# A change to a kernel

A Trainium2 kernel in Tile for eight cores. Each change is traced through the code before it is run; then its result is given, and at the end why.

## The inputs

From the reference program:

~~~python
D_MODEL = 2048
BATCH = 1
SEQ = 512
DEPTH = 1
HEAD_DIM = 64
A_Q_HEADS = 16
A_KV_HEADS = 4
A_GROUP = A_Q_HEADS // A_KV_HEADS
WINDOW = 128
B_HEADS = 16
BLOCK = 128
D_FF = ((8 * D_MODEL // 3 + 255) // 256) * 256
EPS = 1e-6
A_Q_W = A_Q_HEADS * HEAD_DIM
A_KV_W = A_KV_HEADS * HEAD_DIM
B_W = B_HEADS * HEAD_DIM
IN_SPLITS = (A_Q_W, A_KV_W, A_KV_W, B_W, B_W, B_W, D_MODEL, D_MODEL)
IN_WIDTH = sum(IN_SPLITS)
IN_OFFSETS = tuple(int(o) for o in np.cumsum(IN_SPLITS)[:-1])
kernel_name = "hybrid_swa_sink_stickbreaking_gated"
_drawn_inputs = setup_float32
def setup_float32(seed: int = 0) -> dict:
    key = jax.random.key(0)
    ks = jax.random.split(key, 12)
    f32 = jnp.float32
    def w(k, shape, fan_in):
        return jax.random.normal(k, shape, f32) * (fan_in ** -0.5)
    def gain(k, shape):
        return 1.0 + 0.02 * jax.random.normal(k, shape, f32)
    return {
        "x": jax.random.normal(ks[0], (BATCH, SEQ, D_MODEL), f32),
        "norm_mix_g": gain(ks[1], (DEPTH, D_MODEL)),
        "w_in": w(ks[2], (DEPTH, D_MODEL, IN_WIDTH), D_MODEL),
        "sink_logits": 0.5 * jax.random.normal(ks[3], (DEPTH, A_Q_HEADS), f32),
        "w_branch_a": w(ks[4], (DEPTH, A_Q_W, D_MODEL), A_Q_W),
        "w_branch_b": w(ks[5], (DEPTH, B_W, D_MODEL), B_W),
        "w_out": w(ks[6], (DEPTH, D_MODEL, D_MODEL), D_MODEL),
        "norm_ffn_g": gain(ks[7], (DEPTH, D_MODEL)),
        "w_ffn_in": w(ks[8], (DEPTH, D_MODEL, 2 * D_FF), D_MODEL),
        "w_ffn_down": w(ks[9], (DEPTH, D_FF, D_MODEL), D_FF),
        "norm_final_g": gain(ks[10], (D_MODEL,)),
    }
def setup_float32(seed=0):
    import zlib
    import numpy as np
    out = dict(_drawn_inputs(seed))
    spreads = {}
    factors = {'norm_mix_g': 5.139, 'sink_logits': 16.011, 'norm_ffn_g': 4.046, 'norm_final_g': 8.205}
    for name, (base, spread) in spreads.items():
        noise = np.random.default_rng([zlib.crc32(name.encode()), seed]).standard_normal(out[name].shape)
        drawn = base * np.exp(spread * noise) if base else spread * noise
        out[name] = __import__('jax').numpy.asarray(drawn.astype(out[name].dtype))
    for name, factor in factors.items():
        out[name] = (out[name] * factor).astype(out[name].dtype)
    return out
def setup_inputs():
    return {k: jnp.asarray(v).astype(jnp.bfloat16) for k, v in setup_float32(0).items()}
~~~

## The kernel

This version passes the check below.

~~~python
import numpy as np
from concourse import bass, mybir
BF = mybir.dt.bfloat16
F16 = mybir.dt.float16
F32 = mybir.dt.float32
ACTF = mybir.ActivationFunctionType
ALU = mybir.AluOpType
AX = mybir.AxisListType
PSUM = bass.MemoryType.PSUM
EIGHT = ("core_a", "core_b", "hbm")
D = 2048
KT = 16
S = 512
CH = 256
NEG = -1.0e30
EPS = 1e-6
def input_shard_spec():
    return {
        "x": (None, None, EIGHT),
        "norm_mix_g": (None, EIGHT),
        "sink_logits": (None, EIGHT),
        "w_branch_a": (None, None, EIGHT),
        "w_branch_b": (None, None, EIGHT),
        "w_out": (None, None, EIGHT),
        "norm_ffn_g": (None, EIGHT),
        "w_ffn_down": (None, None, EIGHT),
        "norm_final_g": (EIGHT,),
    }
def _bias_table():
    q = np.arange(128)[:, None]
    k = np.arange(256)[None, :]
    dist = 128 + q - k
    valid = (dist >= 0) & (dist < 128)
    tab = np.empty((8, 128, 2, 256), np.float32)
    for c in range(8):
        for h in range(2):
            slope = 2.0 ** (-8.0 * (2 * c + h + 1) / 16)
            tab[c, :, h, :] = np.where(valid, -slope * dist, NEG)
    return tab.reshape(8 * 128, 512)
def kernel(tc, ins, outs):
    nc = tc.nc
    out = outs[0]
    G = [list(range(8))]
    import contextlib
    es = contextlib.ExitStack()
    with es:
        P = lambda name, **kw: es.enter_context(tc.tile_pool(name=name, **kw))
        cst = P("cst", bufs=1)
        wts = P("wts", bufs=1)
        big = P("big", bufs=1)
        reg = P("reg", bufs=1)
        mgp = P("mgp", bufs=1)
        wk = P("wk", bufs=2)
        ps_mm = P("ps_mm", bufs=2, space=PSUM)
        ps_z = P("ps_z", bufs=4, space=PSUM)
        ps_pt = P("ps_pt", bufs=1, space=PSUM)
        ps_o = P("ps_o", bufs=1, space=PSUM)
        es.enter_context(tc.manual_schedule())
        def ld(dst, src):
            nc.sync.dma_start(out=dst, in_=src)
        xown = cst.tile([128, 4, 256], BF, name="xown")
        xr = ins["x"][0].rearrange("(t p) c -> p t c", p=128)
        for i in range(2):
            ld(xown[:, 2 * i:2 * i + 2, :], xr[:, 2 * i:2 * i + 2, :])
        gmb = cst.tile([128, 2], BF, name="gmb")
        nc.scalar.dma_start(out=gmb[:], in_=ins["norm_mix_g"][0].rearrange("(t p) -> p t", p=128))
        apid = nc.scalar.partition_id()
        ahalf = apid // 2
        pid = nc.sync.partition_id()
        half_pid = pid // 2
        nc.scalar.preload_act_table_set("natural_log_exp_and_others")
        identb = cst.tile([128, 128], BF, name="identb")
        nc.gpsimd.memset(identb[:], 0.0)
        nc.gpsimd.affine_select(
            out=identb[:], in_=identb[:], compare_op=ALU.not_equal, fill=1.0, base=0,
            pattern=[[-1, 128]], channel_multiplier=1,
        )
        ones = cst.tile([128, 128], BF, name="ones")
        nc.vector.memset(ones[:], 1.0)
        nones = cst.tile([128, 128], F16, name="nones")
        nc.vector.memset(nones[:], -1.0)
        mhalf = cst.tile([128, 4], F32, name="mhalf")
        nc.vector.memset(mhalf[:], -0.5)
        qp = {b: cst.tile([128, S], F16, name=f"qp{b}") for b in "AB"}
        vA = cst.tile([128, 4, 64], BF, name="vA")
        vB = cst.tile([128, 4, 128], BF, name="vB")
        w_in = ins["w_in"][0]
        def wcols(c0, n):
            return w_in[:, bass.ds(c0, n)].rearrange("(k p) c -> p k c", p=128)
        wq = {}
        for nm, o, n in (("qB", 0, 128), ("kB", 4096, 128), ("v", 8192, 192), ("qA", 14336, 128)):
            wq[nm] = reg.tile([128, KT, n], BF, name="w" + nm, offset=o)
        wg = [reg.tile([128, KT, 256], BF, name=f"wg{b}", offset=22528 + 8192 * b) for b in range(2)]
        def ghalf(pid_, t):
            return w_in[:, bass.ds(pid_ * 256 + 4608, 256)].rearrange("(r t p) c -> t p r c", t=2, p=128)[t]
        nc.scalar.dma_start(out=wg[0][:, 0:KT:2, :], in_=ghalf(apid, 0))
        def warm(n):
            wm = ps_o.tile([128, 512], F32, name="o")
            for _ in range(n):
                nc.tensor.matmul(
                    wm[:], lhsT=ones[:], rhs=ones[:].unsqueeze(1).broadcast_to([128, 4, 128]), start=True, stop=True
                )
        XS = 2.0 ** -6
        gms = cst.tile([128, 2], F32, name="gms")
        nc.vector.tensor_scalar_mul(gms[:], gmb[:], XS)
        hm = {(t, c): cst.tile([128, CH], F16, name=f"hm{t}{c}") for t, c in ((0, 0), (0, 1), (1, 1))}
        hms = cst.tile([128, CH // 2 + 4], F32, name="hm10")
        hm[1, 0] = hms[:, 0:CH // 2].bitcast(F16)
        ssx = hms[:, CH // 2:CH // 2 + 4]
        hT = {
            (t, c): reg.tile([128, 8, CH], F16, name=f"hT{t}{c}", offset=38912 + 8192 * t + 4096 * c)
            for t, c in ((0, 0), (0, 1), (1, 1))
        }
        hTs = cst.tile([128, 8, CH // 2 + 4], F32, name="hT10")
        hT[1, 0] = hTs[:, :, 0:CH // 2].bitcast(F16)
        ssxa = hTs[:, :, CH // 2:CH // 2 + 4]
        warm(4)
        xps = {}
        for c in range(2):
            for t in range(2):
                tp = ps_z.tile([128, CH], BF, name="z")
                for o in range(2):
                    nc.tensor.transpose(
                        tp[:, o * 128:(o + 1) * 128], xown[:, 2 * c + o, t * 128:(t + 1) * 128], identb[:]
                    )
                xps[t, c] = tp
                if t == 0:
                    nc.vector.tensor_scalar_mul(hm[0, c][:], tp[:], gms[:, 0:1])
                    if c == 1:
                        nc.vector.memset(wg[0][:, 1, 0:2], 0.0)
                elif c == 0:
                    nc.scalar.activation(hm[1, 0], tp[:], ACTF.Copy, scale=gms[:, 1:2])
        warm(8)
        xT = cst.tile([128, 2, S], BF, name="xT")
        junk = wts.tile([128, 4, 256], BF, name="jx", offset=16384)
        for i in range(4):
            if i < 2:
                nc.scalar.activation(junk[:, i, :], xown[:, i, :], ACTF.Square, accum_out=ssx[:, i:i + 1])
            else:
                nc.vector.scalar_tensor_tensor(
                    out=junk[:, i, :], in0=xown[:, i, :], scalar=1.0, in1=xown[:, i, :],
                    op0=ALU.mult, op1=ALU.mult, accum_out=ssx[:, i:i + 1],
                )
        for t, c in xps:
            if t and c:
                nc.scalar.activation(hm[1, 1][:], xps[1, 1][:], ACTF.Copy, scale=gms[:, 1:2])
            nc.scalar.copy(xT[:, t, c * CH:(c + 1) * CH], xps[t, c][:])
        def bcast(dst, src, pat):
            sm = sems.pop(0)
            inc = cc.remote_dma_broadcast_einops(dst, src, remote_sem=sm, repeat=pat)
            cc.wait_inc(sm, inc, acquire=[dst])
        def hold(tile_):
            nc.gpsimd.memset(tile_, 0.0)
        shared = [hT[0, 0][:], hT[0, 1][:], hTs[:], hT[1, 1][:]]
        with tc.collective(replica_groups=G, shared_outs=shared, sems=4) as cc:
            sems = list(cc.sems)
            bcast(hT[0, 0][:], hm[0, 0][:], "R p f -> S p R f")
            bcast(hT[0, 1][:], hm[0, 1][:], "R p f -> S p R f")
            bcast(hTs[:], hms[:], "R p f -> S p R f")
            hold(wg[0][:, 9, 0:2])
            bcast(hT[1, 1][:], hm[1, 1][:], "R p f -> S p R f")
            hold(wq["qA"][:, 0, 0:2])
        ntri = cst.tile([128, 128], F16, name="ntri")
        nc.gpsimd.affine_select(
            out=ntri[:], in_=nones[:], compare_op=ALU.is_ge, fill=0.0, base=0,
            pattern=[[-1, 128]], channel_multiplier=1,
        )
        maskB = cst.tile([128, 128], BF, name="maskB")
        nc.gpsimd.memset(maskB[:], 0.0)
        nc.gpsimd.affine_select(
            out=maskB[:], in_=maskB[:], compare_op=ALU.is_gt, fill=NEG, base=0,
            pattern=[[1, 128]], channel_multiplier=-1,
        )
        ident16 = cst.tile([128, 128], F16, name="ident16")
        nc.vector.tensor_copy(ident16[:], identb[:])
        def wcols_t(c0, n, t):
            return w_in[:, bass.ds(c0, n)].rearrange("(r t p) c -> t p r c", t=2, p=128)[t]
        for i in range(2):
            ld(wg[0][:, 8 * i + 1:8 * i + 8:2, :], ghalf(pid, 1)[:, 4 * i:4 * i + 4])
        for t in range(2):
            ld(wq["qA"][:, t::2, :], wcols_t(pid * 128, 128, t))
        ld(wq["v"][:, :, 0:64], wcols((pid % 2) * 256 + half_pid * 64 + 1024, 64))
        for t in range(2):
            ld(wq["v"][:, t::2, 64:192], wcols_t(pid * 128 + 3584, 128, t))
        ld(wq["qB"][:], wcols(pid * 128 + 1536, 128))
        ld(wq["kB"][:], wcols(pid * 128 + 2560, 128))
        bias = cst.tile([128, 2, 256], F32, name="bias")
        btab = nc.inline_tensor(_bias_table(), name="btab")
        ld(bias[:], btab[bass.ds(pid * 128, 128), :].rearrange("p (h k) -> p h k", h=2))
        sink = cst.tile([128, 2], BF, name="sink")
        ld(sink[:], ins["sink_logits"][0].partition_broadcast(128))
        gff = cst.tile([128, 2], BF, name="gff")
        ld(gff[:], ins["norm_ffn_g"][0].rearrange("(t p) -> p t", p=128))
        gfin = cst.tile([128, 256], BF, name="gfin")
        ld(gfin[:], ins["norm_final_g"][:].partition_broadcast(128))
        negsink = cst.tile([128, 2, 2], F32, name="negsink")
        sinkf = cst.tile([128, 2, 2], F32, name="sinkf")
        gfff = cst.tile([128, 2], F32, name="gfff")
        xTg = cst.tile([128, 2, S], F32, name="xTg")
        inv4 = cst.tile([128, 4], F32, name="inv4")
        epsx = cst.tile([128, 1], F32, name="epsx")
        nc.vector.memset(epsx[:], EPS * XS * XS)
        invx = cst.tile([128, S], F32, name="invx")
        def rms_x():
            ms = wk.tile([128, 4], F32, name="ms")
            nc.vector.tensor_reduce(out=ms[:], in_=ssxa.rearrange("p r o -> p o r"), axis=AX.X, op=ALU.add)
            nc.scalar.activation(inv4[:], ms[:], ACTF.Ln, scale=XS * XS / D, bias=epsx[:])
            nc.scalar.activation(inv4[:], inv4[:], ACTF.Exp, scale=-0.5)
            inv_split(inv4, invhl)
        invhl = cst.tile([128, 2, 4], BF, name="invhl")
        def inv_split(inv, hl):
            nc.vector.tensor_copy(hl[:, 0], inv[:])
            nc.vector.tensor_tensor(out=hl[:, 1], in0=inv[:], in1=hl[:, 0], op=ALU.subtract)
        def inv_spread(hl, ib):
            for o in range(hl.shape[2]):
                for m in range(2):
                    nc.tensor.matmul(
                        ib[:, o * 128:(o + 1) * 128], lhsT=hl[:, m, o:o + 1].broadcast_to([128, 128]), rhs=identb[:],
                        start=m == 0, stop=m == 1,
                    )
        def rms_spread():
            ib = ps_z.tile([128, S], F32, name="z")
            inv_spread(invhl, ib)
            nc.scalar.copy(invx[:], ib[:])
        kT = {b: cst.tile([128, S], F16, name=f"kT{b}") for b in "AB"}
        KS = [(t, r) for t in range(2) for r in range(8)]
        def mm_kb(acc, w, col, lo, hi):
            for n in range(lo, hi):
                t, r = KS[n]
                for c in range(2):
                    nc.tensor.matmul(
                        acc[:, c * CH:(c + 1) * CH], lhsT=w[:, 2 * r + t, col:col + 128], rhs=hT[t, c][:, r, :],
                        start=n == 0 and c == 0, stop=n == KT - 1 and c == 1,
                    )
                yield 0.262
        def q_evac(b, acc):
            nc.vector.scalar_tensor_tensor(
                out=qp[b][:], in0=acc[:], scalar=0.125, in1=invx[:], op0=ALU.mult, op1=ALU.mult,
            )
        def run(it):
            for _ in it:
                pass
        OTm = {(b, c): cst.tile([128, CH], BF, name=f"OTm{b}{c}") for b in "AB" for c in range(2)}
        OT = {}
        for i, (b, c) in enumerate(OTm):
            OT[b, c] = big.tile([128, 8, CH], BF, name=f"OT{b}{c}", offset=i * 4096)
        sg = [cst.tile([128, 4, CH], F16, name=f"sg{c}") for c in range(2)]
        def filler():
            for t in range(2):
                acc = ps_mm.tile([128, S], F32, name="mm")
                yield from mm_kb(acc, wg[1], t * 128, 0, 16)
                g_evac(1, t, acc)
        kvm = cst.tile([128, 4, 64], F16, name="kvm")
        kvall = big.tile([128, 8, 4, 64], F16, name="kvall", offset=0)
        kdup = cst.tile([128, 4, 128], F16, name="kdup")
        def project_v():
            for i0 in range(2):
                va = ps_mm.tile([128, 2, 192], F32, name="mm")
                for t in range(2):
                    for o in range(2):
                        for r in range(8):
                            nc.tensor.matmul(
                                va[:, o, :], lhsT=hT[t, i0][:, r, o * 128:(o + 1) * 128], rhs=wq["v"][:, 2 * r + t, :],
                                start=t == o == r == 0, stop=t == 1 and o == 1 and r == 7,
                            )
                for o in range(2):
                    i = 2 * i0 + o
                    nc.scalar.activation(kvm[:, i, :], va[:, o, 0:64], ACTF.Copy, scale=inv4[:, i:i + 1])
                for o in range(2):
                    i = 2 * i0 + o
                    nc.vector.tensor_scalar_mul(vB[:, i, :], va[:, o, 64:192], inv4[:, i:i + 1])
        def k_pick():
            for d in range(2):
                nc.scalar.copy(
                    kdup[:, :, 64 * d:64 * d + 64], kvall[:, bass.ds(ahalf * 2, 1), :, :].rearrange("p o i z -> p (o i) z")
                )
        def v_pick():
            nc.scalar.copy(vA[:], kvall[:, bass.ds(ahalf * 2 + 1, 1), :, :].rearrange("p o i z -> p (o i) z"))
        def kA_tr():
            tp = ps_pt.tile([128, 4, 128], F16, name="pt")
            for i in range(4):
                nc.tensor.transpose(tp[:, i, :], kdup[:, i, :], ident16[:])
            nc.scalar.copy(kT["A"][:], tp[:].rearrange("p i t -> p (i t)"))
        def g_evac(b, t, acc):
            for c in range(2):
                nc.vector.tensor_tensor(
                    out=sg[c][:, 2 * b + t, :], in0=acc[:, c * CH:(c + 1) * CH], in1=invx[:, c * CH:(c + 1) * CH],
                    op=ALU.mult,
                )
        FL = filler()
        spent = [0.0]
        def fill(us):
            end = spent[0] + us
            while spent[0] < end:
                v = next(FL, None)
                if v is None:
                    return
                spent[0] += v
        accg = [ps_mm.tile([128, S], F32, name="mm") for _ in range(2)]
        def mm_quarter(m, t, c, rs=range(8)):
            for r in rs:
                nc.tensor.matmul(
                    accg[m][:, c * CH:(c + 1) * CH], lhsT=wg[0][:, 2 * r + t, m * 128:(m + 1) * 128],
                    rhs=hT[t, c][:, r, :], start=t == 0 and c == 0 and r == 0, stop=t == 1 and c == 1 and r == 7,
                )
        for c in range(2):
            for m in range(2):
                mm_quarter(m, 0, c)
        for rs in (range(4), range(4, 8)):
            for m in range(2):
                mm_quarter(m, 1, 0, rs)
        rms_x()
        for m in range(2):
            mm_quarter(m, 1, 1)
        rms_spread()
        for m in range(2):
            g_evac(0, m, accg[m])
        acc = ps_z.tile([128, S], F32, name="z")
        run(mm_kb(acc, wq["qA"], 0, 0, 16))
        q_evac("A", acc)
        project_v()
        with tc.collective(replica_groups=G, shared_outs=[kvall[:]], sems=1, stream="kv") as cc:
            sems = list(cc.sems)
            bcast(kvall[:], kvm[:], "R p i z -> S p R i z")
            hold(wg[1][:, 0, 0:2])
        ld(wg[1][:], wcols(pid * 256 + 6656, 256))
        wbr = [reg.tile([128, 8, 256], BF, name=f"wbr{b}", offset=55296 + 4096 * b) for b in range(2)]
        ld(wbr[0][:], ins["w_branch_a"][0].rearrange("(k p) c -> p k c", p=128))
        ld(wbr[1][:], ins["w_branch_b"][0].rearrange("(k p) c -> p k c", p=128))
        wo = reg.tile([128, KT, 256], BF, name="wo", offset=63488)
        ld(wo[:], ins["w_out"][0].rearrange("(k p) c -> p k c", p=128))
        wfa = wts.tile([128, KT, 2, 256], BF, name="wfa", offset=0)
        wfb = wts.tile([128, KT, 896], BF, name="wfb", offset=16384)
        w_ff = ins["w_ffn_in"][0]
        def fcols(c0, n):
            return w_ff[:, bass.ds(c0, n)].rearrange("(k p) c -> p k c", p=128)
        for g in range(2):
            ld(wfa[:, :, g, :], fcols(pid * 704 + 5632 * g, 256))
        nc.vector.tensor_scalar_mul(negsink[:], sink[:].unsqueeze(1).broadcast_to([128, 2, 2]), -1.0)
        nc.vector.tensor_copy(sinkf[:], sink[:].unsqueeze(1).broadcast_to([128, 2, 2]))
        nc.vector.tensor_copy(gfff[:], gff[:])
        for t in range(2):
            nc.vector.tensor_scalar_mul(xTg[:, t, :], xT[:, t, :], gfff[:, t:t + 1])
        GR = [[3, 2], [1], [0]]
        units = [(h, g) for g in range(3) for h in range(2)]
        zt, segs_of, sp_of, a_of = {}, {}, {}, {}
        for u in units:
            segs, w = [], 0
            for kb in GR[u[1]]:
                segs.append((kb, w))
                w += S - 128 * kb
            segs_of[u] = (segs, w)
        Lt = {}
        def b_mask(*gs):
            for g in gs:
                for h in range(2):
                    zt[h, g] = ps_z.tile([128, S], F32, name="z")
                    for kb, o in segs_of[h, g][0]:
                        nc.tensor.matmul(
                            zt[h, g][:, o:o + 128], lhsT=identb[:], rhs=maskB[:], start=o == 0, stop=kb == GR[g][-1]
                        )
        def b_z(*gs):
            for g in gs:
                for kb, o in segs_of[0, g][0]:
                    for h in range(2):
                        hr = slice(64 * h, 64 * h + 64)
                        nc.tensor.matmul(
                            zt[h, g][:, o:o + S - 128 * kb], lhsT=kT["B"][hr, kb * 128:(kb + 1) * 128],
                            rhs=qp["B"][hr, kb * 128:S], start=False, stop=True, skip_group_check=True,
                        )
                for h in range(2):
                    u = h, g
                    n, w = units.index(u) % 4, segs_of[u][1]
                    Lt[u] = big.tile([128, S], F32, name=f"L{n}", offset=8192 + 2048 * n)
                    nc.vector.tensor_scalar_min(Lt[u][:, 0:w], zt[u][:, 0:w], 30.0)
        def b_log(*us):
            for u in us:
                L, w = Lt[u], segs_of[u][1]
                nc.scalar.activation(L[:, 0:w], L[:, 0:w], ACTF.Exp)
            for u in us:
                L, w = Lt[u], segs_of[u][1]
                nc.scalar.activation(L[:, 0:w], L[:, 0:w], ACTF.Ln, bias=1.0)
        def b_sp(u):
            h, g = u
            segs, w = segs_of[u]
            sp = mgp.tile([128, S], F16, name=f"sp{h}{g}", offset=1024 * (3 * h + g))
            nc.vector.tensor_tensor(out=sp[:, 0:w], in0=zt[u][:, 0:w], in1=Lt[u][:, 0:w], op=ALU.max)
            for kb, o in segs:
                sp_of[h, kb] = (sp, o)
        def b_back(u):
            h, g = u
            segs, w = segs_of[u]
            z = zt[u]
            for kb, o in segs:
                sp, so = sp_of[h, kb]
                n = S - 128 * kb
                later = [k2 for k2 in range(kb + 1, 4)]
                end = kb == segs[-1][0]
                nc.tensor.matmul(
                    z[:, o:o + n], lhsT=ntri[:], rhs=sp[:, so:so + n], start=False, stop=end and not later,
                    skip_group_check=True,
                )
                for k2 in later:
                    s2, o2 = sp_of[h, k2]
                    n2 = S - 128 * k2
                    nc.tensor.matmul(
                        z[:, o + n - n2:o + n], lhsT=nones[:], rhs=s2[:, o2:o2 + n2], start=False,
                        stop=end and k2 == 3, skip_group_check=True,
                    )
            a = mgp.tile([128, S], BF, name=f"a{h}{g}", offset=1024 * (6 + 3 * h + g))
            nc.scalar.activation(a[:, 0:w], z[:, 0:w], ACTF.Exp)
            for kb, o in segs:
                a_of[h, kb] = (a, o)
        def b_out():
            ob = ps_o.tile([128, S], F32, name="o")
            seq = sorted(a_of, key=lambda t: (t[1], t[0]))
            for n, (h, kb) in enumerate(seq):
                a, o = a_of[h, kb]
                nc.tensor.matmul(
                    ob[64 * h:64 * h + 64, kb * 128:S], lhsT=vB[:, kb, h * 64:h * 64 + 64], rhs=a[:, o:o + S - 128 * kb],
                    start=n < 2, stop=n >= len(seq) - 2,
                )
            for c in range(2):
                nc.vector.tensor_copy(OTm["B", c][:], ob[:, c * CH:(c + 1) * CH])
        ast = {}
        def a_score(pr):
            scs = [ps_z.tile([128, 2, 256], F32, name="z") for _ in range(2)]
            for o in range(2):
                i = 2 * pr + o
                ks = 128 if i == 0 else 0
                for h in range(2):
                    hr = slice(64 * h, 64 * h + 64)
                    nc.tensor.matmul(
                        scs[h][:, o, ks:256], lhsT=qp["A"][hr, i * 128:i * 128 + 128],
                        rhs=kT["A"][hr, 128 * (i - 1) + ks:128 * (i + 1)], start=True, stop=True,
                    )
            for o in range(2):
                i = 2 * pr + o
                ks = 128 if i == 0 else 0
                sb = reg.tile([128, 2, 256], F32, name=f"sb{i}", offset=22528 + 2048 * i)
                for h in range(2):
                    nc.vector.tensor_tensor_reduce(
                        sb[:, h, ks:256], scs[h][:, o, ks:256], bias[:, h, ks:256], scale=-1.0,
                        scalar=negsink[:, 0, h:h + 1], op0=ALU.add, op1=ALU.min, accum_out=nm4[pr][:, o, h:h + 1],
                    )
                ast[i] = [ks, sb]
        nm4 = [cst.tile([128, 2, 2], F32, name=f"nm4{pr}") for pr in range(2)]
        es4 = [cst.tile([128, 2, 2], F32, name=f"es4{pr}") for pr in range(2)]
        l4 = [cst.tile([128, 2, 2], F32, name=f"l4{pr}") for pr in range(2)]
        def a_exp(pr):
            nm, es_, l = nm4[pr], es4[pr], l4[pr]
            nc.vector.tensor_tensor(out=es_[:], in0=sinkf[:], in1=nm[:], op=ALU.add)
            for o in range(2):
                i = 2 * pr + o
                ks, sb = ast[i]
                p = reg.tile([128, 2, 256], F16, name=f"p{i}", offset=14336 + 1024 * i)
                for h in range(2):
                    nc.scalar.activation(
                        p[:, h, ks:256], sb[:, h, ks:256], ACTF.Exp, scale=-1.0, bias=nm[:, o, h:h + 1],
                        accum_out=l[:, o, h:h + 1]
                    )
                ast[i] = [ks, p]
            nc.scalar.activation(es_[:], es_[:], ACTF.Exp)
        def a_norm(pr):
            es_, l = es4[pr], l4[pr]
            nc.vector.tensor_tensor(out=l[:], in0=l[:], in1=es_[:], op=ALU.add)
            nc.vector.reciprocal(l[:], l[:])
            for o in range(2):
                i = 2 * pr + o
                dg = reg.tile([128, 2, 128], F16, name=f"dg{i}", offset=20480 + 512 * i)
                for h in range(2):
                    (nc.gpsimd if o else nc.vector).tensor_scalar_mul(dg[:, h, :], ident16[:], l[:, o, h:h + 1])
                ast[i].append(dg)
        def a_tr(i):
            ks, p, dg = ast[i]
            pt_ps = ps_pt.tile([128, 2, 2, 128], F32, name="pt")
            b0 = ks // 128
            for h in range(2):
                for kb in range(b0, 2):
                    nc.tensor.matmul(
                        pt_ps[:, h, kb, :], lhsT=p[:, h, kb * 128:(kb + 1) * 128], rhs=dg[:, h, :], start=True, stop=True
                    )
            pt = wk.tile([128, 2, 2, 128], BF, name="ptsb")
            nc.scalar.copy(pt[:, :, b0:2, :], pt_ps[:, :, b0:2, :])
            ast[i] = pt
        def a_out(c):
            oa = ps_o.tile([128, 2, 128], F32, name="o")
            seq = [(o, h, kb) for o in range(2) for kb in range(2) for h in range(2) if c or o or kb]
            for n, (o, h, kb) in enumerate(seq):
                i = 2 * c + o
                first = kb == 0 or i == 0
                nc.tensor.matmul(
                    oa[64 * h:64 * h + 64, o, :], lhsT=vA[:, i - 1 + kb, :], rhs=ast[i][:, h, kb, :],
                    start=first, stop=kb == 1,
                )
            nc.vector.tensor_copy(OTm["A", c][:], oa[:].rearrange("p o q -> p (o q)"))
        u = units
        MGm = [[cst.tile([128, CH], BF, name=f"MGm{c}{t}") for t in range(2)] for c in range(2)]
        MG = [[mgp.tile([128, 8, CH], BF, name=f"MG{c}{t}", offset=8192 * c + 4096 * t) for t in range(2)] for c in range(2)]
        accq = ps_o.tile([128, S], F32, name="o")
        run(mm_kb(accq, wq["qB"], 0, 0, 14))
        k_pick()
        kA_tr()
        v_pick()
        run(mm_kb(accq, wq["qB"], 0, 14, 16))
        acck = ps_mm.tile([128, S], F32, name="mm")
        run(mm_kb(acck, wq["kB"], 0, 0, 1))
        a_score(0)
        a_exp(0)
        a_score(1)
        a_exp(1)
        a_norm(0)
        q_evac("B", accq)
        run(mm_kb(acck, wq["kB"], 0, 1, 14))
        b_mask(0, 1)
        run(mm_kb(acck, wq["kB"], 0, 14, 16))
        a_tr(0)
        nc.vector.tensor_tensor(out=kT["B"][:], in0=acck[:], in1=invx[:], op=ALU.mult)
        a_norm(1)
        fill(1.0)
        a_tr(1)
        b_z(0, 1)
        b_log((0, 0), (1, 0))
        a_out(0)
        with tc.collective(replica_groups=G, shared_outs=[OT["A", c][:] for c in range(2)], sems=2, stream="otA") as cc:
            sems = list(cc.sems)
            bcast(OT["A", 0][:], OTm["A", 0][:], "R p f -> S p R f")
            fill(0.6)
            a_tr(2)
            b_sp(u[0])
            b_sp(u[1])
            fill(1.2)
            a_tr(3)
            b_log(u[2])
            fill(0.3)
            b_back(u[0])
            b_back(u[1])
            a_out(1)
            bcast(OT["A", 1][:], OTm["A", 1][:], "R p f -> S p R f")
            hold(wfb[:, 0, 0:2])
            ld(wfb[:, 0:8, 0:448], fcols(pid * 704 + 256, 448)[:, 0:8])
        b_log(u[3])
        b_sp(u[2])
        fill(0.8)
        b_mask(2)
        b_z(2)
        b_sp(u[3])
        b_log(u[4], u[5])
        fill(0.8)
        b_back(u[2])
        fill(0.3)
        b_back(u[3])
        b_sp(u[4])
        b_sp(u[5])
        fill(0.8)
        b_back(u[4])
        b_back(u[5])
        fill(0.5)
        b_out()
        with tc.collective(replica_groups=G, shared_outs=[OT["B", c][:] for c in range(2)], sems=2, stream="otB") as cc:
            sems = list(cc.sems)
            for c in range(2):
                bcast(OT["B", c][:], OTm["B", c][:], "R p f -> S p R f")
            fill(1000)
            for c in range(2):
                for t in range(2):
                    nc.scalar.activation(sg[c][:, t::2, :], sg[c][:, t::2, :], ACTF.Sigmoid)
        shared = [m[:] for mm in MG for m in mm]
        with tc.collective(replica_groups=G, shared_outs=shared, sems=4, stream="mg") as cc:
            sems = list(cc.sems)
            def br_mm(acc, c, t, bi):
                for r in range(8):
                    nc.tensor.matmul(
                        acc[:, bi, :], lhsT=wbr[bi][:, r, t * 128:(t + 1) * 128], rhs=OT["AB"[bi], c][:, r, :],
                        start=r == 0, stop=r == 7,
                    )
            def br_merge(acc, c, t):
                m1 = wk.tile([128, 2, CH], F32, name="m1")
                nc.vector.tensor_tensor(out=m1[:], in0=acc[:], in1=sg[c][:, t::2, :], op=ALU.mult)
                nc.vector.tensor_tensor(out=MGm[c][t][:], in0=m1[:, 0, :], in1=m1[:, 1, :], op=ALU.add)
                bcast(MG[c][t][:], MGm[c][t][:], "R p f -> S p R f")
            for c in range(2):
                accs = [ps_mm.tile([128, 2, CH], F32, name="mm") for _ in range(2)]
                if c == 0:
                    br_mm(accs[0], c, 0, 0)
                    br_mm(accs[1], c, 1, 0)
                for t in range(2):
                    if c:
                        br_mm(accs[t], c, t, 0)
                    br_mm(accs[t], c, t, 1)
                    br_merge(accs[t], c, t)
        H2m = [[cst.tile([128, CH], BF, name=f"H2m{c}{t}") for t in range(2)] for c in range(2)]
        H2 = [[big.tile([128, 8, CH], BF, name=f"H2{c}{t}", offset=c * 8192 + t * 4096) for t in range(2)] for c in range(2)]
        x2b = [cst.tile([128, 2, CH], BF, name=f"x2b{c}") for c in range(2)]
        ssm = [cst.tile([128, 2], F32, name=f"ssm{c}") for c in range(2)]
        ssa = [cst.tile([128, 8, 2], F32, name=f"ssa{c}") for c in range(2)]
        act = {
            (c, j): reg.tile([128, 8, CH], BF, name=f"act{c}{j}", offset=22528 + (6 * c + j) * 4096)
            for c in range(2) for j in range(6)
        }
        ym = [cst.tile([128, 256], BF, name=f"ym{t}") for t in range(4)]
        ssy = [cst.tile([128, 2], F32, name=f"ssy{t}") for t in range(4)]
        ssya = [cst.tile([128, 8, 2], F32, name=f"ssya{t}") for t in range(4)]
        HALVES = [[(0, 256)]] * 3 + [[(0, 192), (192, 256)]]
        epst = cst.tile([128, 1], F32, name="epst")
        nc.vector.memset(epst[:], EPS)
        ya = [mgp.tile([128, 8, 256], BF, name=f"ya{t}", offset=4096 * t) for t in range(4)]
        wd = reg.tile([128, 8, 5, 256], BF, name="wd", offset=0)
        wdh = reg.tile([128, 4, 256], BF, name="wdh", offset=20480)
        wdn = ins["w_ffn_down"][0]
        wdr = wdn.rearrange("(r f) c -> r f c", r=8)
        wdp = wdn.rearrange("(i o f) c -> o f i c", i=4, o=2)
        shared = [*(h[:] for hh in H2 for h in hh), ssa[0][:]]
        with tc.collective(replica_groups=G, shared_outs=shared, sems=5, stream="late") as cc:
            sems = list(cc.sems)
            sqs = {}
            def out_tile(c, t):
                acc = ps_mm.tile([128, CH], F32, name="mm")
                for n, (tk, r) in enumerate(KS):
                    nc.tensor.matmul(
                        acc[:], lhsT=wo[:, 2 * r + tk, t * 128:(t + 1) * 128], rhs=MG[c][tk][:, r, :],
                        start=n == 0, stop=n == KT - 1,
                    )
                xc = xT[:, t, c * CH:(c + 1) * CH]
                nc.vector.scalar_tensor_tensor(
                    out=H2m[c][t][:], in0=acc[:], scalar=gfff[:, t:t + 1], in1=xTg[:, t, c * CH:(c + 1) * CH],
                    op0=ALU.mult, op1=ALU.add,
                )
                x2 = wk.tile([128, CH], F32, name="gt")
                nc.vector.tensor_tensor(out=x2[:], in0=acc[:], in1=xc, op=ALU.add)
                if t == 0:
                    sqs[c] = wk.tile([128, 2, CH], BF, name="pb")
                nc.scalar.activation(sqs[c][:, t, :], x2[:], ACTF.Square)
                nc.scalar.copy(x2b[c][:, t, :], x2[:])
                bcast(H2[c][t][:], H2m[c][t][:], "R p f -> S p R f")
            def ss_part(c):
                sp_ = ps_pt.tile([128, 2], F32, name="pt")
                for o in range(2):
                    for t in range(2):
                        nc.tensor.matmul(
                            sp_[:, o:o + 1], lhsT=sqs[c][:, t, o * 128:(o + 1) * 128], rhs=ones[:, 0:1],
                            start=t == 0, stop=t == 1,
                        )
                nc.vector.tensor_copy(ssm[c][:], sp_[:])
                bcast(ssa[c][:], ssm[c][:], "R p o -> S p R o")
            out_tile(0, 0)
            out_tile(0, 1)
            out_tile(1, 0)
            ss_part(0)
            hold(wfb[:, 8, 0:896])
            ld(wfb[:, 8:16, 0:448], fcols(pid * 704 + 256, 448)[:, 8:16])
            ld(wfb[:, :, 512:896], fcols(pid * 704 + 5632 + 256, 384))
            ld(wfb[:, :, 448:512], fcols(pid * 704 + 5632 + 640, 64))
            out_tile(1, 1)
            nc.scalar.preload_act_table_set("silu_and_others")
        def ffw(j, g, k):
            if j < 2:
                return wfa[:, k, g, j * 128:(j + 1) * 128]
            c0 = 512 * g + (j - 2) * 128
            return wfb[:, k, c0:c0 + 128]
        hls = {}
        def inv_pre(c):
            ms = wk.tile([128, 2], F32, name="ms2")
            nc.vector.tensor_reduce(out=ms[:], in_=ssa[c][:].rearrange("p r o -> p o r"), axis=AX.X, op=ALU.add)
            nc.vector.tensor_scalar(out=ms[:], in0=ms[:], scalar1=1.0 / D, scalar2=EPS, op0=ALU.mult, op1=ALU.add)
            inv2 = wk.tile([128, 2], F32, name="inv2")
            nc.gpsimd.tensor_tensor(out=inv2[:], in0=ms[:], in1=mhalf[:, 0:2], op=ALU.pow)
            hls[c] = wk.tile([128, 2, 2], BF, name="hl")
            inv_split(inv2, hls[c])
        inv_pre(0)
        invb = {}
        def inv_bc(c):
            ib_ps = ps_z.tile([128, CH], F32, name="z")
            inv_spread(hls[c], ib_ps)
            invb[c] = wk.tile([128, CH], F32, name="invb")
            nc.scalar.copy(invb[c][:], ib_ps[:])
        def ffn_mm(c, j):
            if j == 5:
                acc = ps_z.tile([128, CH], F32, name="z")
                for n, (t, r) in enumerate(KS):
                    nc.tensor.matmul(
                        acc[:], lhsT=wfb[:, 2 * r + t, 384:512], rhs=H2[c][t][:, r, :],
                        start=n == 0, stop=n == KT - 1,
                    )
                return 64, acc[0:64], acc[64:128]
            acc = ps_z.tile([128, 2, CH], F32, name="z")
            for g in range(2):
                if g == 1 and c == j == 0:
                    ss_part(1)
                    inv_bc(0)
                for n, (t, r) in enumerate(KS):
                    nc.tensor.matmul(
                        acc[:, g, :], lhsT=ffw(j, g, 2 * r + t), rhs=H2[c][t][:, r, :],
                        start=n == 0, stop=n == KT - 1,
                    )
            return 128, acc[:, 0, :], acc[:, 1, :]
        def ffn_act(c, j, n, ga, ua):
            ia, iu = (invb[c][0:64], invb[c][64:128]) if j == 5 else (invb[c][:], invb[c][:])
            am = wk.tile([128, CH], BF, name=("am0", "am1", "ptsb")[j % 3])
            gt = wk.tile([128, CH], F32, name="gt")
            nc.vector.tensor_tensor(out=gt[0:n], in0=ga, in1=ia, op=ALU.mult)
            sl = wk.tile([128, CH], F32, name="sl")
            nc.scalar.activation(sl[0:n], gt[0:n], ACTF.Silu)
            ut = wk.tile([128, CH], F32, name="lb")
            nc.vector.tensor_tensor(out=ut[0:n], in0=ua, in1=iu, op=ALU.mult)
            nc.vector.tensor_tensor(out=am[0:n], in0=sl[0:n], in1=ut[0:n], op=ALU.mult)
            bcast(act[c, j][0:n], am[0:n], "R p f -> S p R f")
        for c in range(2):
            shared = [act[c, j][:] for j in range(6)] + ([ssa[1][:]] if c == 0 else [])
            with tc.collective(replica_groups=G, shared_outs=shared, sems=len(shared), stream=f"ff{c}") as cc:
                sems = list(cc.sems)
                for j in ((0, 1, 2, 3, 4, 5), (0, 1, 5, 2, 3, 4))[c]:
                    got = ffn_mm(c, j)
                    if c == 0 and j == 3:
                        inv_pre(1)
                    if c == 0 and j == 4:
                        inv_bc(1)
                    ffn_act(c, j, *got)
                    if c == 0 and j == 1:
                        hold(wd[:, 0, 0, 0:2])
                        for r in range(8):
                            ld(wd[:, r], wdr[r, 0:640, :].rearrange("(j p) c -> p j c", p=128))
                        ld(wdh[0:64], wdp[0, 640:704])
                        ld(wdh[64:128], wdp[1, 640:704])
                    if (c, j) == (0, 5) or (c, j) == (1, 2):
                        nc.vector.tensor_copy(act[c, 5][64:128, 0:8:2, :], act[c, 5][0:64, 1:8:2, :])
        inv3s, obs = {}, {}
        def down(tt):
            c, o = divmod(tt, 2)
            tok = slice(o * 128, (o + 1) * 128)
            hv = HALVES[tt]
            for n, (a, b) in enumerate(hv):
                y = ps_mm.tile([128, b - a], F32, name="mm")
                for t in range(2):
                    lo, hi = max(a, 128 * t), min(b, 128 * t + 128)
                    if lo < hi:
                        nc.tensor.matmul(
                            y[:, lo - a:hi - a], lhsT=x2b[c][:, t, tok], rhs=identb[:, lo - 128 * t:hi - 128 * t],
                            start=lo == a, stop=False,
                        )
                for i in range(4):
                    nc.tensor.matmul(
                        y[:], lhsT=act[c, 5][:, 2 * i, tok], rhs=wdh[:, i, a:b], start=False, stop=False
                    )
                for j in range(5):
                    for r in range(8):
                        nc.tensor.matmul(
                            y[:], lhsT=act[c, j][:, r, tok], rhs=wd[:, r, j, a:b], start=False,
                            stop=j == 4 and r == 7,
                        )
                jk = wk.tile([128, 256], BF, name="jk")
                nc.scalar.activation(jk[:, 0:b - a], y[:], ACTF.Square, accum_out=ssy[tt][:, n:n + 1])
                nc.vector.tensor_tensor(out=ym[tt][:, a:b], in0=y[:], in1=gfin[:, a:b], op=ALU.mult)
                if n == len(hv) - 1:
                    bcast(ssya[tt][:, :, 0:n + 1], ssy[tt][:, 0:n + 1], "R p f -> S p R f")
                bcast(ya[tt][:, :, a:b], ym[tt][:, a:b], "R p f -> S p R f")
        def norm(tt):
            n = len(HALVES[tt])
            ms = wk.tile([128, 1], F32, name="ms3")
            nc.vector.tensor_reduce(out=ms[:], in_=ssya[tt][:, :, 0:n], axis=AX.XY, op=ALU.add)
            inv3 = inv3s[tt] = wk.tile([128, 1], F32, name="inv3")
            nc.scalar.activation(inv3[:], ms[:], ACTF.Ln, scale=1.0 / D, bias=epst[:])
            nc.scalar.activation(inv3[:], inv3[:], ACTF.Exp, scale=-0.5)
        def store(tt):
            inv3 = inv3s[tt]
            ob = big.tile([128, D], BF, name=f"ob{tt}", offset=4096 * tt)
            src = ya[tt][:].rearrange("p r f -> p (r f)")
            dst = out[0, tt * 128:(tt + 1) * 128, :]
            for a, b in ((0, 640), (640, 1664)):
                nc.vector.tensor_scalar_mul(ob[:, a:b], src[:, a:b], inv3[:])
                if a == 0:
                    nc.scalar.activation(ob[:, 1664:D], src[:, 1664:D], ACTF.Copy, scale=inv3[:])
                    if tt != 2:
                        nc.scalar.dma_start(out=dst[:, 1664:D], in_=ob[:, 1664:D])
                if tt == 2 and a:
                    b = D
                nc.sync.dma_start(out=dst[:, a:b], in_=ob[:, a:b])
        shared = [*(y[:] for y in ya), *(s_[:] for s_ in ssya)]
        with tc.collective(replica_groups=G, shared_outs=shared, sems=9, stream="down") as cc:
            sems = list(cc.sems)
            nc.scalar.preload_act_table_set("natural_log_exp_and_others")
            for tt in range(4):
                down(tt)
                if tt:
                    store(tt - 1)
                norm(tt)
            store(3)
~~~

## The check

Each version is built for the chip and then run in the instruction-level simulator with its race detector on. The run must end, and the outputs must be finite and agree with the reference within bounds. A version can fail by a data race, a semaphore race, a deadlock, NaN or inf, wrong values, a read of memory that it has not written, or a refusal by the build. The simulator fills memory that was never written with NaN and refuses most reads of bytes that still belong to an earlier tile. Tile gives a tile its slot at its first write; tiles of one tag take their slots in the order in which the code first writes them, while other ready work may be reordered; a deadlock over slots is found when the kernel is built.

## Change 1, to the kernel above

~~~diff
--- before.py
+++ after.py
@@ -387,6 +387,19 @@
             nc.vector.tensor_tensor(out=sp[:, 0:w], in0=zt[u][:, 0:w], in1=Lt[u][:, 0:w], op=ALU.max)
             for kb, o in segs:
                 sp_of[h, kb] = (sp, o)
+                if kb == 3:
+                    suf[h, 3] = [(sp, o, 128)]
+        suf = {}
+        def b_suffix(h, kb):
+            e = nc.gpsimd if kb == 2 else nc.vector
+            sp, o = sp_of[h, kb]
+            sf = mgp.tile([128, 256], F16, name=f"sf{h}{kb}", offset=12288 + 512 * (2 * h + kb - 1))
+            for n, (s2, o2, w) in enumerate(suf[h, kb + 1]):
+                e.tensor_tensor(
+                    out=sf[:, 128 * n:128 * n + w], in0=sp[:, o + 128 * n + 128:o + 128 * n + 128 + w],
+                    in1=s2[:, o2:o2 + w], op=ALU.add,
+                )
+            suf[h, kb] = [(sp, o, 128), (sf, 0, S - 128 * kb - 128)]
         def b_back(u):
             h, g = u
             segs, w = segs_of[u]
@@ -394,19 +407,18 @@
             for kb, o in segs:
                 sp, so = sp_of[h, kb]
                 n = S - 128 * kb
-                later = [k2 for k2 in range(kb + 1, 4)]
                 end = kb == segs[-1][0]
                 nc.tensor.matmul(
-                    z[:, o:o + n], lhsT=ntri[:], rhs=sp[:, so:so + n], start=False, stop=end and not later,
+                    z[:, o:o + n], lhsT=ntri[:], rhs=sp[:, so:so + n], start=False, stop=end and kb == 3,
                     skip_group_check=True,
                 )
-                for k2 in later:
-                    s2, o2 = sp_of[h, k2]
-                    n2 = S - 128 * k2
-                    nc.tensor.matmul(
-                        z[:, o + n - n2:o + n], lhsT=nones[:], rhs=s2[:, o2:o2 + n2], start=False,
-                        stop=end and k2 == 3, skip_group_check=True,
-                    )
+                off = o + 128
+                for s2, o2, n2 in suf[h, kb + 1] if kb < 3 else ():
+                    nc.tensor.matmul(
+                        z[:, off:off + n2], lhsT=nones[:], rhs=s2[:, o2:o2 + n2], start=False,
+                        stop=end and off + n2 == o + n, skip_group_check=True,
+                    )
+                    off += n2
             a = mgp.tile([128, S], BF, name=f"a{h}{g}", offset=1024 * (6 + 3 * h + g))
             nc.scalar.activation(a[:, 0:w], z[:, 0:w], ACTF.Exp)
             for kb, o in segs:
@@ -529,6 +541,8 @@
             a_tr(2)
             b_sp(u[0])
             b_sp(u[1])
+            for h in range(2):
+                b_suffix(h, 2)
             fill(1.2)
             a_tr(3)
             b_log(u[2])
@@ -550,6 +564,8 @@
         b_back(u[2])
         fill(0.3)
         b_back(u[3])
+        for h in range(2):
+            b_suffix(h, 1)
         b_sp(u[4])
         b_sp(u[5])
         fill(0.8)
@@ -759,8 +775,8 @@
             ms = wk.tile([128, 1], F32, name="ms3")
             nc.vector.tensor_reduce(out=ms[:], in_=ssya[tt][:, :, 0:n], axis=AX.XY, op=ALU.add)
             inv3 = inv3s[tt] = wk.tile([128, 1], F32, name="inv3")
-            nc.scalar.activation(inv3[:], ms[:], ACTF.Ln, scale=1.0 / D, bias=epst[:])
-            nc.scalar.activation(inv3[:], inv3[:], ACTF.Exp, scale=-0.5)
+            nc.scalar.activation(inv3[:], ms[:], ACTF.Sqrt, scale=1.0 / D, bias=epst[:])
+            nc.vector.reciprocal(inv3[:], inv3[:])
         def store(tt):
             inv3 = inv3s[tt]
             ob = big.tile([128, D], BF, name=f"ob{tt}", offset=4096 * tt)
@@ -778,7 +794,7 @@
         shared = [*(y[:] for y in ya), *(s_[:] for s_ in ssya)]
         with tc.collective(replica_groups=G, shared_outs=shared, sems=9, stream="down") as cc:
             sems = list(cc.sems)
-            nc.scalar.preload_act_table_set("natural_log_exp_and_others")
+            nc.scalar.preload_act_table_set("sqrt_and_others")
             for tt in range(4):
                 down(tt)
                 if tt:
~~~

### Trace

1. The diff by hunk.
   - `b_sp` records `suf[h, 3]` when `kb == 3`.
   - `b_suffix` is new. It allocates `sf{h}{kb}` [128, 256] F16 in `mgp` at `12288 + 512 * (2 * h + kb - 1)`, with adds on `nc.gpsimd` for kb 2 and on `nc.vector` for kb 1.
   - `b_back` replaces one matmul per later block by one per `suf` entry, in the same `ps_z` bank `z`, with new `stop` terms.
   - `b_suffix(h, 2)` is called inside the otA collective, and `b_suffix(h, 1)` after `b_back(u[3])`.
   - `norm` uses Sqrt on ScalarE, then `reciprocal` on VectorE, both on tag `inv3`.
   - The preloaded table set becomes `sqrt_and_others`.

2. Names and order in Python. `suf = {}` is executed before any call of `b_sp`, so the closure finds it. `units` is u0=(0,0), u1=(1,0), u2=(0,1), u3=(1,1), u4=(0,2), u5=(1,2). `b_sp(u[0])` and `b_sp(u[1])` set `suf[0,3]` and `suf[1,3]`, because `GR[0]` is [3, 2]. `b_suffix(h, 2)` follows them and needs `sp_of[h,2]`, set by the same calls. `b_suffix(h, 1)` needs `sp_of[h,1]` from `b_sp(u[2])` and `b_sp(u[3])`, both earlier. `b_back` of g=0, 1, 2 needs `suf[h,3]`, `suf[h,2]`, `suf[h,1]`; each exists by then. No missing key.

3. Do the sums cover the right columns? Group 0 has kb 3 at column 0, width 128, and kb 2 at 128, width 256.
   - kb=2: the one entry is (sp, 0, 128). `sf[:, 0:128] = sp[:, 256:384] + sp[:, 0:128]`, which is block 2 and block 3 at queries 384 to 511. `suf[h,2]` is (sp, 128, 128) and (sf, 0, 128).
   - kb=1: o=0, width 384. n=0 gives `sf[:, 0:128] = sp1[:, 128:256] + sp2[:, 128:256]`, queries 256 to 383. n=1 gives `sf[:, 128:256] = sp1[:, 256:384] + sf2[:, 0:128]`, queries 384 to 511. `suf[h,1]` is (sp1, 0, 128) and (sf, 0, 256).

   Since `nones` sums over all partitions with weight -1, adding blocks elementwise first gives the same product. Every column of `sf` that is read has been written: 128 for kb 2, 256 for kb 1.

4. The matmuls in `b_back`. For u0, kb=3: the `ntri` product on 0:128, `end` false. For kb=2: `ntri` on 128:384, then off=256, n2=128, and 256+128 = 128+256, so `stop` is true on the last one. For u2: n=384, entries at off 128 and 256, the second ending at 384 = o+n. For u4: n=512, entries 128:256 and 256:512, the second stopping. These are the columns the old products touched for k2 = kb+1 onward. Is accumulation still intact? The bits were set by `b_mask` and `b_z` over these columns, and none of the new matmuls has `start=True`. By the Trainium skill's PSUM page, a matmul without `first_mm` adds where the bit is set. The partial sum therefore continues.

5. F16 precision. `sp` comes from a maximum of z and a softplus, stored as F16 already. A sum of up to three such values stays far from 65504 for scores of this scale, and adds one or two F16 roundings of relative 2^-11 each. The sum over 128 rows is in fp32 PSUM. The extra error is of the order of that already carried by `sp`.

6. Space. `sf01` starts at 12288, `sf02` 12800, `sf11` 13312, `sf12` 13824; the last ends at 14336. `sp` occupies 0 to 6143 and `a` 6144 to 12287, so no live overlap there. The pool already reaches 16384 through `MG` and `ya`, so it does not grow.

7. MG11 occupies 12288 to 16383 and was formerly first to use those bytes; now it lies over all four `sf` tiles. Can a peer's broadcast land in MG11 while `sf11` is still read by `b_back(u[5])`? The collective "mg" lists every `MG` tile in `shared_outs`, and MG00 to MG10 already lie over `sp` and `a`, whose last readers are the same `b_back` calls and `b_out`. `sf`'s last readers are those TensorE matmuls and the VectorE adds, and `b_out` follows them on TensorE. A core's readiness for the collective depends on the releases of the overlapped tiles, which include the readers of `sf`, and its peers wait for it. The overlap is covered.

8. Engine legality. The kb=2 add on GpSimd has F16 operands wholly in SBUF; no PSUM operand, so the Trainium skill's rule against GpSimd touching PSUM is respected. All operands start at partition 0, so the VectorE adds for kb=1 have both SBUF inputs in the same quadrant. Neither is a reduction.

9. Could the GpSimd adds close a cycle? They stand between `bcast(OT["A", 0]...)` and the one for A1. If GpSimd has to wait there for A0 from all peers, each peer sends A0 after its `a_out(0)`, which precedes every use of `sf`. The adds' own inputs come from VectorE `b_sp(u[0])` and `b_sp(u[1])`, which need `zt` and `b_log`, neither waiting on GpSimd's later work. `b_back(u[2])` then waits on `sf02`, and A1 needs only `a_out(1)`, earlier on TensorE. The VectorE kb=1 adds wait on `sf12` and `sf02`, already issued on GpSimd. No cycle.

10. The norm. VectorE reduces `ms`, ScalarE writes `inv3 = sqrt(ms/2048 + EPS)`, VectorE inverts it in place, and `store(tt)` reads it on both engines; Tile tracks these dependencies. The value is positive because of `epst`, so no inf. Tag `inv3` has 2 slots: `inv3` of tt=2 reuses that of tt=0, whose readers in `store(0)` are issued in trip 1, before `norm(2)`. VectorE's reciprocal waits only for Sqrt, which waits only for the reduce just ahead. The next `down` has its Square on ScalarE after Sqrt and its `ym` product after the reciprocal, with no loop between them.

11. The table set. Sqrt is the anchor of `sqrt_and_others`; the skill lists copy as filler in every set. Square is not named there, though its budget is that of the simple functions, and the skill says a pass puts a load before any activation whose set is not active. The measured Sqrt error of 58 ULP is well below bf16 output rounding. No leftover Ln or Exp follows this preload.

12. Weighing. No fault was found. The riskiest new access is `sf` under MG11, closed by `shared = [m[:] for mm in MG for m in mm]` with the collective's readiness. The next is the GpSimd add inside otA, which depends on nothing that follows it. The forecast is a pass.

Verdict before the run: it passes the check (chance of passing: 88 in 100).

### Result

The version passed the check.

## Why change 1 passed

A near version read memory that it had not written, or went out of bounds:

~~~text
concourse.bass_interp.WorkerFailure: Worker process crashed during simulation: 1 (exit code 1), 2 (exit code 1), 4 (exit code 1), 5 (exit code 1), 7 (exit code 1), 8 (exit code 1)
Worker 1 raised RuntimeError: Attempt to read data for sbuf tensor a02_839 (id: 119) accessed memory that's partially uninitialized
(The other workers' errors are in this exception's `raised`, and on stderr.)
~~~

From that version to this one:

~~~diff
--- before.py
+++ after.py
@@ -414,10 +414,10 @@
                 )
                 off = o + 128
-                for s2, o2, w in suf[h, kb + 1] if kb < 3 else ():
-                    nc.tensor.matmul(
-                        z[:, off:off + w], lhsT=nones[:], rhs=s2[:, o2:o2 + w], start=False,
-                        stop=end and off + w == o + n, skip_group_check=True,
-                    )
-                    off += w
+                for s2, o2, n2 in suf[h, kb + 1] if kb < 3 else ():
+                    nc.tensor.matmul(
+                        z[:, off:off + n2], lhsT=nones[:], rhs=s2[:, o2:o2 + n2], start=False,
+                        stop=end and off + n2 == o + n, skip_group_check=True,
+                    )
+                    off += n2
             a = mgp.tile([128, S], BF, name=f"a{h}{g}", offset=1024 * (6 + 3 * h + g))
             nc.scalar.activation(a[:, 0:w], z[:, 0:w], ACTF.Exp)
~~~

The weak spot was the name `w` in `b_back`. `segs, w = segs_of[u]` sets the unit's full width, and after the loops `nc.scalar.activation(a[:, 0:w], z[:, 0:w], ACTF.Exp)` uses it. The passing version names the suffix width `n2`, so `w` survives: 384, 384 and 512 columns for groups 0, 1 and 2.

The near version wrote `for s2, o2, w in suf[h, kb + 1]`, and Python leaves the last value in `w`. For unit (0, 2) the entries are 128 and 256 wide, so Exp wrote only columns 0:256 of `a02`. `b_out` sorts by block, so its first matmul, (h, kb) = (0, 0), reads `a[:, o:o + S - 128 * kb]`, columns 0:512. The message names `a02_839` as "partially uninitialized", which is this tile. The deciding rule, that a loop target rebinds the function's name, comes from the code; the simulator's refusal of unwritten bytes is from the message.

The suffix sums hold too: every sf tile is allocated 256 columns wide, sf02 and sf12 are written and read over 0:128 only, sf01 and sf11 over 0:256, and every new matmul keeps `start=False`. The sf tiles lie in the first 2048 bytes of MG11, which starts at 12288, and are used before it; the run raised no race there.

The trace in hindsight. The forecast was right. Steps 3 and 4 decided it: the suffix columns and the accumulation recount correctly, as do the offsets of step 6 and the slot order of step 10. Step 4 stopped at the matmuls and never followed `w` to the Exp of `a`, where the near version broke. Step 7 rested on a guess about the builder, "A core's readiness for the collective depends on the releases of the overlapped tiles"; the passing run settles that no race was reported over MG11, and shows nothing of a chip. The run also settles the doubts over F16 rounding and a cycle through the GpSimd adds.

To carry over. When a change adds a loop inside a function whose later lines use a width, check that no loop target rebinds that name, and compare the columns written with those the consumer reads.
